# A change to a kernel

A Trainium2 kernel in Tile. Each change is traced through the code before it is run; then its result is given, and at the end why.

## The inputs

From the reference program:

~~~python
D_MODEL = 1024
BATCH = 1
SEQ = 1024
DEPTH = 1
DEC_BATCH = 1
DEC_SEQ = 64
PAST_LEN = 512
CHUNK = 64
HEAD_DIM = 64
D_MIX = D_MODEL
FOX_HEADS = 8
FOX_W = FOX_HEADS * HEAD_DIM
POOL_GROUPS = 4
POOL_W = D_MIX // 4
POOL_GC = POOL_W // POOL_GROUPS
POOL_WINDOWS = (2, 4, 8, 16)
POOL_STATE = max(POOL_WINDOWS) - 1
MEM_HEADS = 4
MEM_W = MEM_HEADS * HEAD_DIM
MEM_TOKENS = 256
QBLK = 128
EPS = 1e-6
NEG = -1e30
SCALE = HEAD_DIM ** -0.5
IN_SIZES = (FOX_W, FOX_W, FOX_W, FOX_W, FOX_HEADS, POOL_W, POOL_W, MEM_W, MEM_W)
IN_SPLITS = tuple(int(i) for i in np.cumsum(IN_SIZES)[:-1])
D_IN = int(sum(IN_SIZES))
kernel_name = "hymba_fox_pool_mem_stream_step"
_drawn_inputs = setup_inputs
def setup_inputs(seed: int = 0) -> dict:
    key = jax.random.key(seed)
    ks = jax.random.split(key, 20)
    nrm = jax.random.normal
    f32 = jnp.float32
    return {
        "x_prompt": nrm(ks[0], (BATCH, SEQ, D_MODEL), f32),
        "x_sample": nrm(ks[1], (DEC_BATCH, DEC_SEQ, D_MODEL), f32),
        "mem_prompt": nrm(ks[2], (BATCH, MEM_TOKENS, D_MODEL), f32),
        "cache_fox_k": nrm(ks[3], (DEPTH, DEC_BATCH, PAST_LEN, FOX_HEADS, HEAD_DIM), f32),
        "cache_fox_v": nrm(ks[4], (DEPTH, DEC_BATCH, PAST_LEN, FOX_HEADS, HEAD_DIM), f32),
        "cache_fox_logf": jax.nn.log_sigmoid(3.0 + nrm(ks[5], (DEPTH, DEC_BATCH, PAST_LEN, FOX_HEADS), f32)),
        "cache_mem_k": nrm(ks[6], (DEPTH, DEC_BATCH, MEM_TOKENS, MEM_HEADS, HEAD_DIM), f32),
        "cache_mem_v": nrm(ks[7], (DEPTH, DEC_BATCH, MEM_TOKENS, MEM_HEADS, HEAD_DIM), f32),
        "state_pool": nrm(ks[8], (DEPTH, DEC_BATCH, POOL_STATE, POOL_W), f32),
        "g_norm": 1.0 + 0.02 * nrm(ks[9], (DEPTH, D_MODEL), f32),
        "w_in": nrm(ks[10], (DEPTH, D_MODEL, D_IN), f32) * D_MODEL ** -0.5,
        "b_f": jax.random.uniform(ks[11], (DEPTH, FOX_HEADS), f32, 1.0, 5.0),
        "w_pool": nrm(ks[12], (DEPTH, POOL_GROUPS, POOL_GC, POOL_GC), f32) * POOL_GC ** -0.5,
        "pool_scale": 0.5 + 0.1 * nrm(ks[13], (DEPTH, POOL_W), f32),
        "g_mem": 1.0 + 0.02 * nrm(ks[14], (DEPTH, D_MODEL), f32),
        "w_mem_kv": nrm(ks[15], (DEPTH, D_MODEL, 2 * MEM_W), f32) * D_MODEL ** -0.5,
        "w_out": nrm(ks[16], (DEPTH, D_MIX, D_MODEL), f32) * D_MIX ** -0.5,
        "g_final": 1.0 + 0.02 * nrm(ks[17], (D_MODEL,), f32),
    }
def setup_inputs(seed=0):
    import zlib
    import numpy as np
    out = dict(_drawn_inputs(seed))
    spreads = {}
    factors = {'cache_fox_logf': 5.678,
     'state_pool': 5.649,
     'g_norm': 2.824,
     'g_mem': 2.884,
     'g_final': 2.862}
    for name, (base, spread) in spreads.items():
        noise = np.random.default_rng([zlib.crc32(name.encode()), seed]).standard_normal(out[name].shape)
        drawn = base * np.exp(spread * noise) if base else spread * noise
        out[name] = __import__('jax').numpy.asarray(drawn.astype(out[name].dtype))
    for name, factor in factors.items():
        out[name] = (out[name] * factor).astype(out[name].dtype)
    return out
~~~

## The kernel

This version passes the check below. Parts that the changes do not touch are left out, as marked.

~~~python
from contextlib import ExitStack
import concourse.bass as bass
import concourse.tile as tile
from concourse import mybir
from concourse._compat import with_exitstack
F32 = mybir.dt.float32
F32R = mybir.dt.float32r
BF16 = mybir.dt.bfloat16
AF = mybir.ActivationFunctionType
ALU = mybir.AluOpType
AX = mybir.AxisListType
P = 128
D = 1024
KT = 8
NPR = 1024
NSA = 64
NT = NPR + NSA
PAST = 512
HD = 64
MEM = 256
EPS = 1e-6
SCALE = HD ** -0.5
BIG = 3.0e38
MARGIN = 0.4
HB = 1
WARM = 10
CH = [(0, 256), (256, 512), (768, 320)]
LAST = (2, 1, 0)
NQ = NT + NSA
TQ, TK, TGF, TU, TGP, TQM, TGM = 0, 4, 8, 12, 14, 16, 18
class Op:
    __slots__ = (
        "eng", "fn", "args", "kw", "dur", "lat", "port", "mode", "table", "succ", "npred", "ready",
        "level", "seq", "start", "end", "bytes", "rank", "ways",
    )
class Planner:
    ENG = ("tensor", "vector", "scalar", "gpsimd", "sync")
    OUTS = ("out", "accum_out")
    def __init__(self, nc, tc):
        self.nc, self.tc = nc, tc
        self.ops = []
        self.acc = {}
        self.slots = {}
        self.alloc = {}
        self.users = {}
        self.home = {}
        self.free = {e: 0.0 for e in self.ENG}
        self.lock = {"vector": 0.0, "gpsimd": 0.0}
        self.mode = self.table = None
        self.dma = [0.0] * 16
        for e in self.ENG:
            setattr(self, e, _Eng(self, e))
    def tile(self, pool, shape, dtype, tag=None, name=None, bufs=None):
        kw = {} if bufs is None else {"bufs": bufs}
        t = pool.tile(shape, dtype, tag=tag or name, name=name, **kw)
        self.home[t.tensor.name] = pool.name
        key = (pool.name, tag or name)
        n = pool.bufs if bufs is None else bufs
        ring = self.slots.setdefault(key, [])
        ring.append(t.tensor.name)
        if len(ring) > n:
            self.alloc[t.tensor.name] = ring[-n - 1]
        return t
    @staticmethod
    def box(ap):
        t = ap.tensor
        if bass.MemoryType.PSUM in str(ap.space):
            return t.name, 0, P, 0, 1 << 30
        row = 1
        for d in list(t.shape)[1:]:
            row *= d
        lo = hi = ap.offset
        for step, n in ap.ap:
            hi += step * (n - 1)
        p0, p1 = lo // row, hi // row
        if p0 == p1:
            return t.name, p0, p0, lo % row, hi % row
        hf = lo % row + sum(s * (n - 1) for s, n in ap.ap if s < row)
        return t.name, p0, p1, lo % row, min(hf, row - 1)
    def add(self, eng, fn, args, kw):
        op = Op()
        op.eng, op.fn, op.args, op.kw = eng, fn, args, kw
        op.seq, op.succ, op.npred, op.ready, op.level = len(self.ops), [], 0, 0.0, 0.0
        op.mode = op.table = op.start = op.bytes = None
        op.port = False
        aps = [(i == 0, a) for i, a in enumerate(args)] + [(k in self.OUTS, a) for k, a in kw.items()]
        aps = [(w, a) for w, a in aps if hasattr(a, "tensor")]
        writes = [a for w, a in aps if w]
        reads = [a for w, a in aps if not w]
        self.cost(op, writes, reads)
        homes = {self.home.get(a.tensor.name) for a in writes + reads}
        into = {self.home.get(a.tensor.name) for a in writes}
        urgent = into & {"ps", "pt", "po"} if eng == "tensor" else "pp" in homes or "wp" in into
        op.rank = -1 if urgent else 0
        preds = set()
        for w, a in aps:
            name, p0, p1, f0, f1 = self.box(a)
            hist = self.acc.setdefault(name, [])
            keep = []
            for h in hist:
                hw, q0, q1, g0, g1, o = h
                hit = q0 <= p1 and p0 <= q1 and g0 <= f1 and f0 <= g1
                if hit and (w or hw) and o is not op:
                    preds.add(o)
                if not (w and hit and p0 <= q0 and q1 <= p1 and f0 <= g0 and g1 <= f1) or o is op:
                    keep.append(h)
            keep.append((w, p0, p1, f0, f1, op))
            self.acc[name] = keep
            self.users.setdefault(name, []).append(op)
        for o in preds:
            self.link(o, op)
        self.ops.append(op)
        return op
    @staticmethod
    def link(o, op):
        if o.start is not None:
            op.ready = max(op.ready, o.end + o.lat)
        elif op not in o.succ:
            o.succ.append(op)
            op.npred += 1
    def cost(self, op, writes, reads):
        size = lambda a: a.free_size()
        sb = lambda a: bass.MemoryType.PSUM not in str(a.space) and bass.MemoryType.DRAM not in str(a.space)
        n = size(writes[0]) if writes else 1
        e, fn = op.eng, op.fn
        op.lat = 0.10
        if e == "tensor":
# ... lines 128 to 132 left out
            f32 = lhs.dtype == F32
            if fn == "transpose" or op.kw.get("is_transpose"):
                op.dur = max(0.108 * cols / 128, 0.00085 * n)
            elif f32:
                op.dur = 2 * max(0.108 * cols / 128, 0.0009 * n)
            else:
                op.dur = max(0.108, 0.008 + 0.000435 * n)
            op.lat = 0.25
        elif fn == "dma_start":
            run = min(a.ap[-1][1] if a.ap[-1][0] == 1 else 1 for a in (writes[0], reads[0]))
            total = 1
            for d in writes[0].shape:
                total *= d
            slow = [next((c for _, c in a.ap if c > 1), 1) for a in (writes[0], reads[0])]
            op.ways = max(k for k in range(1, 17) if not any(c % k for c in slow))
            op.dur = 0.5
            op.bytes = total / run / op.ways * (0.009 + 4 * run / 27300)
            op.lat = 4.0 + op.bytes
        elif e == "vector":
            if fn in ("tensor_tensor_reduce", "tensor_reduce"):
                n = size(reads[0])
            one = fn in ("tensor_scalar", "tensor_copy")
            fast = one and all(sb(a) for a in writes + reads)
            op.dur = 0.2 + 0.00054 * n if fast else 0.15 + 0.00104 * n
            if "accum_out" in op.kw:
                op.dur += 0.08
            wide = [a for a in reads if a.free_size() > 1 or n == 1]
            op.port = fast and n > 8 or sum(sb(a) for a in wide) > 1
        elif e == "scalar":
# ... lines 162 to 171 left out
    def flush(self, margin):
# ... lines 173 to 183 left out
        for op in reversed(ops):
            op.level = max([s.level for s in op.succ], default=0.0) + op.dur + op.lat
        waiting = {e: [o for o in ops if o.eng == e and not o.npred] for e in self.ENG}
        lock = self.lock
        done = []
        while len(done) < len(ops):
# ... lines 190 to 220 left out
            for s in op.succ:
                same = s.eng == e and op.bytes is None
                gap = 0.0 if same else op.lat
                if s.eng == "tensor" and not same:
                    gap += margin
                s.ready = max(s.ready, op.end + gap)
                s.npred -= 1
                if s.npred == 0:
                    waiting[s.eng].append(s)
        done.sort(key=lambda o: o.start)
        with self.tc.manual_schedule():
# ... lines 232 to 234 left out
class _Eng:
    def __init__(self, plan, eng):
        self._plan, self._eng = plan, eng
    def __getattr__(self, fn):
        return lambda *a, **k: self._plan.add(self._eng, fn, a, k)
class _Pool:
    def __init__(self, plan, pool):
        self._plan, self._pool = plan, pool
    def tile(self, shape, dtype, tag=None, name=None, bufs=None):
        return self._plan.tile(self._pool, shape, dtype, tag, name, bufs)
# ... lines 245 to 251 left out
):
    nc = Planner(tc.nc, tc)
    PSUM = bass.MemoryType.PSUM
    def pool(name, bufs, space=None, to=ctx):
        kw = {} if space is None else {"space": space}
        return _Pool(nc, to.enter_context(tc.tile_pool(name=name, bufs=bufs, **kw)))
    cp = pool("cp", 1)
    dram = pool("dram", 1, bass.MemoryType.DRAM)
    pp, ps, pt, po = (pool(n, 2, PSUM) for n in ("pp", "ps", "pt", "po"))
    big = pool("big", 1)
    wp = pool("wp", 2)
    rp = pool("rp", 5)
    uid = [0]
    done = set()
    def nm(s):
        uid[0] += 1
        return f"{s}_{uid[0]}"
    def pst():
        return ps.tile([P, 512], F32, tag="s", name=nm("s"))
    def ptt():
        return pt.tile([P, 512], F32, tag="pt", name=nm("pt"))
    def ppt():
        return pp.tile([P, 512], F32, tag="pp", name=nm("pp"))
    def row(name):
        return rp.tile([P, 512], F32, tag="row", name=nm(name))
    def otile():
        return po.tile([P, 512], F32, tag="o", name=nm("o"))
    def mm(out, lhsT, rhs, start, stop):
        nc.tensor.matmul(out, lhsT=lhsT, rhs=rhs, start=start, stop=stop)
    def half(par):
        return slice(64 * par, 64 * par + 64), slice(64 - 64 * par, 128 - 64 * par)
    qd = [dram.tile([4 * HD, 2, NQ], F32, name=f"qd{j}") for j in range(6)]
    kd = [dram.tile([4 * HD, NT + PAST], F32, name=f"kd{j}") for j in range(4)]
    md = [dram.tile([4 * HD, 2 * MEM], F32, name=f"md{j}") for j in range(2)]
    gated = [
        [dram.tile([r, n], F32, name=f"gated{r}_{t0}") for t0, n in CH] for r in (768, 256)
    ]
    catd = [dram.tile([D, 256 if c < 4 else NSA], F32, name=f"catd{c}") for c in range(5)]
    rsd = dram.tile([5, 24, P], F32, name="rsd")
    gpd = dram.tile([160, P], F32, name="gpd")
    gsd = dram.tile([40, P], F32, name="gsd")
    st = ExitStack()
    sp = pool("sp", 1, to=st)
    def cload(name, src, shp, eng=None, pool=cp):
        t = pool.tile(shp, F32, name=name)
        if eng is not None:
            eng.dma_start(t, src)
        return t
    gn_s = cload("gn_s", gn, [P, KT], nc.scalar, pool=sp)
    gm_s = cload("gm_s", None, [P, KT], pool=sp)
    ident = cload("ident", ident_d, [P, P])
    bf_s = cload("bf_s", None, [P, 8], pool=sp)
# ... lines 304 to 308 left out
    ones1 = cp.tile([P, 1], F32, name="ones1")
    nc.vector.memset(ones1, 1.0)
    onesm = sp.tile([P, P], F32, name="onesm")
    nc.vector.memset(onesm, 1.0)
    zt = sp.tile([P, 9, 8], F32, name="zt")
    nc.vector.memset(zt, 0.0)
    zall = sp.tile([P, 25, 8], F32, name="zall")
    nc.gpsimd.memset(zall, 0.0)
    lfs = zall[:, 20:25, :]
    rcol = cp.tile([P, 12], F32, name="rcol")
    wm = sp.tile([P, 512], BF16, name="wm")
    nc.vector.memset(wm, 0.0)
    warm = otile()
    for _ in range(WARM):
        mm(warm, wm[:, :P], wm, True, True)
    sq0 = sp.tile([P, 1], F32, name="sq0")
    nc.scalar.activation(sq0, ones1, AF.Sqrt)
    def xset(s):
        return [
            big.tile([P, KT, n], F32R, tag=f"x{s}{c}", name=f"x{s}{c}")
            for c, (_, n) in enumerate(CH)
        ]
    xhi = xset("h")
    xlo = xset("l")
    def quarter_ms(out, ss):
        nc.vector.tensor_scalar(out, ss, 0.25 / D, 0.25 * EPS, op0=ALU.mult, op1=ALU.add)
    def rsqrt(out, ms, pool):
        m, n = ms.shape
        t = pool.tile([P, 4], F32, tag="rsb", name=nm("rt"))[:m, :n]
        nc.scalar.activation(t, ms, AF.Sqrt)
        nc.vector.reciprocal(out, t)
        if n == 1:
            nc.vector.scalar_tensor_tensor(out, out, ms, t, op0=ALU.mult, op1=ALU.add)
        else:
            nc.vector.tensor_tensor(out, out, ms, op=ALU.mult)
            nc.vector.tensor_tensor(out, out, t, op=ALU.add)
        nc.vector.reciprocal(out, out)
    WC = 1056
    def split_w(raw, n, a, eng=None, pool=None):
        hi = (pool or wp).tile([P, WC], F32R, tag="whi", name=nm("whi"))
        lo = (pool or wp).tile([P, WC], F32R, tag="wlo", name=nm("wlo"))
        nc.scalar.copy(hi[:, :n], raw[:, :n])
        step = n if eng else 512
        for c in range(0, n, step):
            e = slice(c, c + step)
            (eng or nc.gpsimd).tensor_tensor(lo[:, e], raw[:, e], hi[:, e], op=ALU.subtract)
        v = lambda t: t[:, :n].rearrange("p (a b) -> p a b", a=a)
        return v(hi), v(lo)
    def nat(pool):
        return pool.tile([P, D], F32, tag="nat", name=nm("nat"), bufs=3)
    def load_w(src, a, b, eng=None, pool=None, rpool=None):
        raw = nat(rpool) if rpool else wp.tile([P, D], F32, tag="wr", name=nm("wr"), bufs=1)
        nc.sync.dma_start(raw[:, : a * b].rearrange("p (a b) -> p a b", a=a), src)
        return split_w(raw, a * b, a, eng, pool)
    def load_v(g, a, wpool_, rpool, steps=(4,), hi_eng=None, lo_eng=None):
        gw = 264 if g == 0 else 256
        raw = rpool.tile([P, WC], F32, tag="wr", name=nm("wr"), bufs=3)[:, : 4 * gw]
        hi = wpool_.tile([P, WC], F32R, tag="whi", name=nm("whi"))[:, : 4 * gw]
        lo = wpool_.tile([P, WC], F32R, tag="wlo", name=nm("wlo"))[:, : 4 * gw]
# ... lines 368 to 380 left out
    def mm3(acc, trip, n):
        for i, (l, r) in enumerate(trip):
            mm(acc, l, r, i == 0, i == n - 1)
    def split_g(raw, g_s, n, hi, lo, ks=range(KT)):
        for k in ks:
            nc.scalar.activation(hi(k), raw[:, k, :n], AF.Copy, scale=g_s[:, k : k + 1])
            nc.vector.scalar_tensor_tensor(
                lo(k), raw[:, k, :n], g_s[:, k : k + 1], hi(k), op0=ALU.mult, op1=ALU.subtract
            )
    def rstd(pool, src, n, col):
        nt = (n + P - 1) // P
        ss = pool.tile([P, 4], F32, tag="ss4", name=nm("ss4"))
# ... lines 393 to 405 left out
        ms = pool.tile([P, 4], F32, tag="rsa", name=nm("ms"))[:, :nt]
# ... lines 407 to 409 left out
    def vacc():
        vt_n[0] += 1
        return (ppt, pst, ppt, pst, otile, ptt, pst)[vt_n[0] % 7]()
# ... lines 413 to 453 left out
    rb = cp.tile([P, NT], F32, name="rb")
    def bcast(dst, cols):
        acc = pst()
        n = 0
        for col, m in cols:
            nc.tensor.transpose(
                acc[:, n : n + m], rcol[:m, col : col + 1].to_broadcast([m, P]), ident[:m, :m]
            )
            n += m
        nc.vector.tensor_copy(dst, acc[:, :n])
    def f_chain1(fp):
        z = zt.rearrange("p a b -> p (a b)")
        t = {}
        for nme in ("az", "e", "l", "mn", "r"):
            t[nme] = fp.tile([P, 72], F32, tag="fc" + nme, name=nm("fc"), bufs=1)
# ... lines 469 to 486 left out
        tall = fp.tile([P, 25, 8], F32, tag="tall", name="tall", bufs=1)
# ... lines 488 to 497 left out
    def f_chain2(tall):
        gps = pst()
        f = lambda t: t.rearrange("p a b -> p (a b)")
        mm(gps[:, :200], onesm, f(tall), True, False)
        mm(gps[:, :200], tri, f(zall), False, True)
        return gps
# ... lines 504 to 510 left out
        gt = ptt()
# ... lines 512 to 521 left out
    def proj_chunk(w, evac, ci):
        wh, wl = w
        t0, n = CH[ci]
        acc = ppt()
        trip = []
        for k in range(KT):
            xh, xl = xhi[ci][:, k, :], xlo[ci][:, k, :]
            trip += [(wh[:, k, :], xh), (wh[:, k, :], xl), (wl[:, k, :], xh)]
        mm3(acc[:, :n], trip, 24)
        evac(acc, ci, t0, n)
    wq = {}
    def get_w(tidx):
        if tidx not in wq:
            wq[tidx] = load_w(wt[tidx], KT, P)
        return wq[tidx]
    def proj(tidx, evac):
        w = get_w(tidx)
        for ci in range(3):
            proj_chunk(w, evac, ci)
            next(side[0], None)
    side = [iter(())]
    def proj2(t1, e1, t2, e2):
        we = [(get_w(t), e) for t, e in ((t1, e1), (t2, e2))]
        for ci in LAST:
            for w, e in we:
                proj_chunk(w, e, ci)
    def halves():
        return rp.tile([P, 2, NQ], F32R, tag="hl", name=nm("hl"), bufs=HB)
    def split(hl, src, c0, n):
        hi, lo = hl[:, 0, c0 : c0 + n], hl[:, 1, c0 : c0 + n]
        nc.scalar.copy(hi, src)
        nc.gpsimd.tensor_tensor(lo, src, hi, op=ALU.subtract)
    def q_tile(j):
        hl = halves()
        def f(acc, ci, t0, n):
            t = row("qr")
            nc.vector.scalar_tensor_tensor(
                t[:, :n], acc[:, :n], SCALE, rb[:, t0 : t0 + n], op0=ALU.mult, op1=ALU.mult
            )
            if ci == 2:
                nc.vector.tensor_copy(t[:, n : n + NSA], t[:, n - NSA : n])
            for a, b, c in ((0, 512, 0), (512, NPR, P), (NPR, NQ, -512)):
                a, b = max(a, t0), min(b, t0 + n + (NSA if ci == 2 else 0))
                if a < b:
                    split(hl, t[:, a - t0 : b - t0], a + c, b - a)
            if ci == 2:
                for r in range(4):
                    nc.sync.dma_start(qd[j][r * HD : r * HD + HD], hl[r // 2 :: 2].bitcast(F32))
        return f
    def store_k(dst, hl, c0, n):
        for r in range(4):
            nc.sync.dma_start(
                dst[r * HD : r * HD + HD, c0 : c0 + n], hl[r // 2 :: 2, r % 2, :n].bitcast(F32)
            )
    def small_halves():
        return sp.tile([P, 2, 512], F32R, tag="hm", name=nm("hm"), bufs=2)
    def cache_k(dst, src, j, c0, n):
        raw = sp.tile([P, 512], F32, tag="ck", name=nm("ck"))
        nc.sync.dma_start(raw[:, :n], src[j * P : j * P + P, :])
        hl = small_halves()
        split(hl, raw[:, :n], 0, n)
        store_k(dst[j], hl, c0, n)
    def k_tile(j):
        hl = halves()
        def f(acc, ci, t0, n):
            t = row("kr")
            nc.vector.tensor_tensor(t[:, :n], acc[:, :n], rb[:, t0 : t0 + n], op=ALU.mult)
            nc.sync.dma_start(kT_o[j * P : j * P + P, t0 : t0 + n], t[:, :n])
            split(hl, t[:, :n], t0, n)
            if ci == 2:
                store_k(kd[j][:, :], hl[:, :, :NPR], 0, NPR)
                store_k(kd[j][:, :], hl[:, :, NPR:], NPR + PAST, NSA)
        return f
    def gate_tile(r0):
        def f(acc, ci, t0, n):
            t = row("gr")
            nc.vector.tensor_tensor(t[:, :n], acc[:, :n], rb[:, t0 : t0 + n], op=ALU.mult)
            th = row("gt")
            nc.scalar.activation(th[:, :n], t[:, :n], AF.Tanh, scale=0.5)
            nc.vector.scalar_tensor_tensor(
                t[:, :n], th[:, :n], 1.0, t[:, :n], op0=ALU.add, op1=ALU.mult
            )
            g, r = divmod(r0, 768)
            nc.sync.dma_start(gated[g][ci][r : r + P, :n], t[:, :n])
        return f
    with st:
        xp = pool("xp", 2, to=st)
        xTr = xT.rearrange("(k p) t -> p k t", p=P)
        ws = {0: [], 1: []}
        sx = xp.tile([P, KT, P], F32R, tag="sx", name="sx", bufs=1)
        def load_x(ci):
            t0, n = CH[ci]
            raw = xp.tile([P, KT, 512], F32, tag="xr", name=f"xr{ci}", bufs=2)
            steps = (2, 2, 2, 2) if ci == 2 else (4, 4)
            for i, step in enumerate(steps):
                a = sum(steps[:i])
                nc.sync.dma_start(raw[:, a : a + step, :n], xTr[:, a : a + step, t0 : t0 + n])
                if ci == 2:
                    if a % 4 == 0:
                        gen = load_v(0, a // 4, wp, xp, (2, 2), None, (nc.vector, nc.gpsimd)[a // 4])
                        ws[0].append(next(gen))
                    else:
                        next(gen)
# ... lines 625 to 631 left out
        def load_r(ci):
            t0, n = CH[ci]
            rstd(xp, xn[t0 : t0 + n], n, t0 // P)
        def proj_v(ci):
            t0, n = CH[ci]
            ts = range(t0 // P, (t0 + n + P - 1) // P)
            for g in (0, 1):
                if ci == 2 and g == 0:
                    v_tiles(g, ts, ws[g])
                else:
                    for t in ts:
                        v_tiles(g, [t], ws[g])
            bcast(rb[:, t0 : t0 + n], [(t, P if t < 8 else NSA) for t in ts])
        def load_c():
            nc.sync.dma_start(ident, ident_d)
            nc.sync.dma_start(bf_s, bf.unsqueeze(0).to_broadcast([P, 8]))
        def load_w1():
            for a in (0, 1):
                ws[1].append(next(load_v(1, a, xp, xp, (4,), (None, nc.vector)[a])))
        load_x(2)
        load_c()
# ... lines 653 to 657 left out
        for ci in (0, 1):
# ... lines 659 to 666 left out
        for j in range(4):
            cache_k(kd, ckT, j, NPR, PAST)
        for j in range(2):
            cache_k(md, cmkT, j, MEM, MEM)
        rbm = xp.tile([P, MEM], F32, tag="rbm", name="rbm", bufs=1)
        mhl = xp.tile([P, KT, 512], F32R, tag="xr", name="mhl", bufs=2)
# ... lines 673 to 721 left out
    ap_ = pool("ap", 2)
    def small(shape, tag):
        return ap_.tile(shape, F32, tag=tag, name=nm(tag), bufs=6)
    def split_v(dst, src, par):
        a, b = half(par)
        nc.scalar.copy(dst[:, :, a], src)
        nc.gpsimd.tensor_tensor(dst[:, :, b], src, dst[:, :, a], op=ALU.subtract)
    def load_q(j, par):
        out = []
        for tag, c0, n in (("qa", 0, 512 + P), ("qb", 512 + P, 512)):
            q = ap_.tile([P, 2, n], F32R, tag=tag, name=nm(tag), bufs=1)
            nc.sync.dma_start(q.bitcast(F32), qd[j][par * P : par * P + P, :, c0 : c0 + n])
            out.append(q)
        return out
    def q_part(q, c):
        t = q[c in (2, 3)]
        c0, n = ((0, 256), (256, 256), (0, 256), (256, 256), (512, P))[c]
        return t[:, 0, c0 : c0 + n], t[:, 1, c0 : c0 + n]
    def score(out, q, qs, kst, ks0, n):
        mm(out, q[0][:, qs], kst[:, ks0 : ks0 + n], True, False)
        mm(out, q[1][:, qs], kst[:, ks0 : ks0 + n], False, True)
    def nbt(n):
        tag, w = ("nb", 512) if n <= 512 else ("nc", NPR)
        return ap_.tile([P, w], F32, tag=tag, name=nm(tag))
    def ptile(n=1024):
        tag, w, bufs = ("P", 512, 4) if n <= 512 else ("Q", 1024, 3)
        return ap_.tile([P, w], F32, tag=tag, name=nm(tag), bufs=bufs)
    def softmax_tail(Pt, m, rows, n, rs, src=None):
        nc.scalar.activation(
            Pt[:rows, :n], Pt[:rows, :n] if src is None else src, AF.Exp, bias=m,
            scale=-1.0 if src is None else 1.0, accum_out=rs[:rows],
        )
    rsum = ap_.tile([P, 5, 24], F32, name="rsum_all", bufs=1)
    def rs_col(c, head, i=0):
        return rsum[:, c, 12 * i + head : 12 * i + head + 1]
    def store_rinv(c):
        m, n = (P, 24) if c < 4 else (NSA, 12)
        ri = small([P, 24], "rinv")
        nc.vector.reciprocal(ri[:m, :n], rsum[:m, c, :n])
        tp = ptt()
        nc.tensor.transpose(tp[:n, :m], ri[:m, :n], ident[:m, :m])
        rt = row("rt")
        nc.vector.tensor_copy(rt[:n, :m], tp[:n, :m])
        nc.sync.dma_start(rsd[c, :n, :m], rt[:n, :m])
    def pt_split(src, a, b):
        hi = ap_.tile([P, 512], F32R, tag="phi", name=nm("phi"))
        lo = ap_.tile([P, 512], F32R, tag="plo", name=nm("plo"))
        nc.scalar.copy(hi[:, a:b], src[:, a:b])
        nc.vector.tensor_tensor(lo[:, a:b], src[:, a:b], hi[:, a:b], op=ALU.subtract)
        return hi, lo
    def finish(acc, par, row0, t0, n):
        r, o = half(par)
        rows = slice(row0 + 64 * par, row0 + 64 * par + 64)
        t = ap_.tile([P, 256], F32, tag="ot", name=nm("ot"))
        nc.scalar.copy(t[r, :n], acc[o, :n])
        cat = ap_.tile([P, 256], F32, tag="cat", name=nm("cat"), bufs=3)
        nc.vector.tensor_tensor(cat[r, :n], acc[r, :n], t[r, :n], op=ALU.add)
        nc.sync.dma_start(catd[t0 // 256][rows, :n], cat[r, :n])
    def fox_load(h):
        par = h % 2
        rows = slice(64 * h, 64 * h + 64)
        ks = ap_.tile([P, NT + PAST], F32R, tag="ks", name=nm("ks"))
        nc.sync.dma_start(ks.bitcast(F32), kd[h // 2][par * P : par * P + P, :])
        vs = ap_.tile([P, 8, P], F32R, tag="vs", name=nm("vs"))
        raw = ap_.tile([P, 13, HD], F32, tag="vraw", name=nm("vraw"), bufs=1)
# ... lines 787 to 792 left out
    def fox_unit(h, c, ks, vs, q):
# ... lines 794 to 797 left out
        r0 = 8 * c * (c + 1) + h * (2 * c + 2)
# ... lines 799 to 802 left out
        bm = ap_.tile([P, P], F32, tag="bm", name=nm("bm"))
# ... lines 804 to 879 left out
    def sample_pv(Pt, nt, raw, v0, par, row0):
        pc = ap_.tile([P, 320], F32, tag="pc", name=nm("pc"), bufs=1)
# ... lines 882 to 899 left out
        g = ap_.tile([P, NSA], F32, tag="og", name=nm("og"))
        nc.scalar.copy(g[HD:], acc[HD:, :NSA])
        nc.sync.dma_start(catd[4][rows, :], g[HD:])
    def mem_load(h):
        par = h % 2
        rows = slice(64 * h, 64 * h + 64)
        km = ap_.tile([P, NT + PAST], F32R, tag="ks", name=nm("km"))
        nc.sync.dma_start(km[:, : 2 * MEM].bitcast(F32), md[h // 2][par * P : par * P + P, :])
        vm = ap_.tile([P, 8, P], F32R, tag="vs", name=nm("vm"))
        raw = ap_.tile([P, 13, HD], F32, tag="vraw", name=nm("vraw"), bufs=1)
        nc.sync.dma_start(raw[:, 0:2, :], mv_o[:, rows].rearrange("(t p) c -> p t c", p=P))
        nc.sync.dma_start(raw[:, 2:4, :], cmv[:, rows].rearrange("(t p) c -> p t c", p=P))
        split_v(vm[:, 0:2], raw[:, 0:2], par)
        return km, vm, raw, load_q(4 + h // 2, par)
# ... lines 914 to 936 left out
        hl = pt_split(tp, 0, 512)
# ... lines 938 to 958 left out
    UW = 15 + NPR + 15 + NSA
    US = 15 + NPR + 15
    UT = {}
    def u_tile(t):
        u = ap_.tile([P, UW], F32, tag="u", name=nm("u"), bufs=1)
        UT[t] = u
        nc.gpsimd.memset(u[:, 0:15], 0.0)
        nc.sync.dma_start(u[:, 15 + NPR : US], spT[t * P : t * P + P, :])
        def f(acc, ci, t0, n):
            n1 = min(n, NPR - t0)
            nc.vector.tensor_tensor(
                u[:, 15 + t0 : 15 + t0 + n1], acc[:, :n1], rb[:, t0 : t0 + n1], op=ALU.mult
            )
            if ci == 2:
                nc.vector.tensor_tensor(u[:, US:UW], acc[:, n1:n], rb[:, NPR:], op=ALU.mult)
                nc.sync.dma_start(uT_o[t * P : t * P + P, 0:15], u[:, NPR : 15 + NPR])
                nc.sync.dma_start(uT_o[t * P : t * P + P, 15:30], u[:, UW - 15 : UW])
        return f
    PM = [(i, 256, i) for i in range(0, NPR, 256)] + [(15 + NPR, NSA, NPR)]
    def pool_mix(t):
        u = UT[t]
        wr = ap_.tile([P, P], F32, tag="wpr", name=nm("wpr"), bufs=1)
        wh = ap_.tile([P, P], F32R, tag="wph", name=nm("wph"), bufs=1)
        wl = ap_.tile([P, P], F32R, tag="wpl", name=nm("wpl"), bufs=1)
        nc.sync.dma_start(wr, wpool[t])
        nc.scalar.copy(wh, wr)
        nc.vector.tensor_tensor(wl, wr, wh, op=ALU.subtract)
        al, up = slice(0, P), slice(64, P)
        for a, n, c0 in PM:
            s1, s2 = (ap_.tile([P, 272], F32, tag=g, name=nm(g), bufs=1) for g in ("s1", "s2"))
            hi = ap_.tile([P, 256], F32R, tag="po", name=nm("ph"))
            lo = ap_.tile([P, 256], F32R, tag="pl", name=nm("pl"), bufs=1)[:, :n]
            w = n + 15
            def step(dst, sr, sh, rows, valid, base=0):
                nc.gpsimd.tensor_tensor(
                    dst[rows, valid + sh : w], sr[rows, base + valid + sh : base + w],
                    sr[rows, base + valid : base + w - sh], op=ALU.add,
                )
                return valid + sh
            v1 = step(s1, u, 1, al, 0, a)
            if t == 0:
                step(s2, s1, 2, up, v1)
            else:
                v2 = step(s2, s1, 2, al, v1)
                v3 = step(s1, s2, 4, al, v2)
                step(s2, s1, 8, up, v3)
            x0 = a + 15
            for r, s in ((slice(0, 64), s1), (up, s2)):
                if c0 == 0:
                    f = small([P, 16], "fix")
                    nc.vector.tensor_tensor(f[r], s[r, 15:31], icnt[r, t, :], op=ALU.mult)
                nc.vector.scalar_tensor_tensor(
                    s1[r, 15:w], s[r, 15:w], winv[r, t : t + 1], u[r, x0 : x0 + n],
                    op0=ALU.mult, op1=ALU.subtract,
                )
                if c0 == 0:
                    nc.vector.tensor_tensor(s1[r, 15:31], f[r], u[r, x0 : x0 + 16], op=ALU.subtract)
            nc.scalar.copy(hi[:, :n], s1[:, 15:w])
            nc.vector.tensor_tensor(lo, s1[:, 15:w], hi[:, :n], op=ALU.subtract)
            acc = ppt()
            mm(acc[:, :n], wh, hi[:, :n], True, False)
            mm(acc[:, :n], wh, lo, False, False)
            mm(acc[:, :n], wl, hi[:, :n], False, True)
            g = ap_.tile([P, 256], F32, tag="po", name=nm("po"))
            nc.scalar.activation(g[:, :n], acc[:, :n], AF.Copy, scale=psc_s[:, t : t + 1])
            rows = slice(512 + t * P, 512 + t * P + P)
            b = c0
            while b < c0 + n:
                e = min(b // 256 * 256 + 256, c0 + n)
                nc.sync.dma_start(
                    catd[b // 256][rows, b % 256 : b % 256 + e - b], g[:, b - c0 : e - c0]
                )
                b = e
            yield
    def out_prep(t):
        m = P if t < 8 else NSA
        ci = 0 if t < 2 else 1 if t < 6 else 2
        o, oc = t * P - CH[ci][0], t % 2 * P
        kv = lambda x: x[:, :D].rearrange("p (k t) -> p k t", k=KT)
        hk = lambda x, w: x[:, : w * m].rearrange("p (k t) -> p k t", k=w)
        ch = kv(wp.tile([P, WC], F32R, tag="whi", name=nm("chi")))
        if t < 8:
            cl = kv(wp.tile([P, WC], F32R, tag="wlo", name=nm("clo")))
        else:
            cl = ch[:, :, m:]
        w = 512 // m
        rt = ptile()[:, : 6 * m].rearrange("p (k t) -> p k t", k=6)
        for par in (0, 1):
            nc.sync.dma_start(
                rt[64 * par : 64 * par + 64],
                rsd[min(t // 2, 4)].rearrange("(i k a) t -> i a k t", i=2, a=2)[
                    t % 2, par, :, :m
                ].unsqueeze(0).to_broadcast([64, 6, m]),
            )
        for a in range(0, KT, w):
            ct, gt = hk(ptile(512), w), hk(ptile(512), w)
            nc.sync.dma_start(
                ct, catd[t // 2][a * P : (a + w) * P, oc : oc + m].rearrange("(k p) t -> p k t", p=P)
            )
            for g, e0, e1 in ((0, 0, 6), (1, 6, 8)):
                b0, b1 = max(a, e0), min(a + w, e1)
                if b0 < b1:
                    nc.sync.dma_start(
                        gt[:, b0 - a : b1 - a, :],
                        gated[g][ci][(b0 - e0) * P : (b1 - e0) * P, o : o + m].rearrange(
                            "(k p) t -> p k t", p=P
                        ),
                    )
            ks = slice(a, a + w)
            for b0, b1, o0 in ((0, 4, 0), (6, 8, 2)):
                b0, b1 = max(a, b0), min(a + w, b1)
                if b0 < b1:
                    c_ = ct[:, b0 - a : b1 - a, :]
                    nc.vector.tensor_tensor(c_, c_, rt[:, b0 - o0 : b1 - o0, :], op=ALU.mult)
            nc.gpsimd.tensor_tensor(ct, ct, gt, op=ALU.mult)
            nc.scalar.activation(ch[:, ks, :m], ct, AF.Copy, scale=0.5)
            nc.vector.scalar_tensor_tensor(
                cl[:, ks, :m], ct, 0.5, ch[:, ks, :m], op0=ALU.mult, op1=ALU.subtract
            )
        return ch, cl
    order = (8, 0, 1, 2, 3, 4, 5, 6, 7)
    prep = {}
    gfb = []
    wi = [0]
    whi, wlo = [None] * 3, [None] * 3
    def load_wout():
        gfb.append(ap_.tile([P, UW], F32, tag="u", name="gfb", bufs=1)[:, :D])
        nc.sync.dma_start(gfb[0], gfin.unsqueeze(0).to_broadcast([P, D]))
        for ci in LAST:
            c, w = ((2, 256), (0, 512), (1, 256))[ci]
            kk = 1024 // w
            n = CH[ci][1]
            c0 = (0, 512, 768)[c]
            a = big.tile([P, KT, n], F32R, tag=f"xh{ci}", name=f"wh{c}")
            b = big.tile([P, KT, n], F32R, tag=f"xl{ci}", name=f"wl{c}")
            for i, k0 in enumerate(range(0, KT, kk)):
                raw = ptile() if i % 2 else wp.tile([P, D], F32, tag="wr", name=nm("wr"), bufs=1)
                raw = raw.rearrange("p (k c) -> p k c", k=kk)
                nc.sync.dma_start(
                    raw,
                    wout[k0 * P : (k0 + kk) * P, c0 : c0 + w].rearrange("(k p) c -> p k c", p=P),
                )
                ks = slice(k0, k0 + kk)
                nc.scalar.copy(a[:, ks, :w], raw)
                eng, parts = (nc.gpsimd, 2) if (wi[0] + i) % 3 else (nc.vector, 1)
                for p in range(parts):
                    z = slice(p * kk // parts, (p + 1) * kk // parts)
                    d = slice(k0 + z.start, k0 + z.stop)
                    eng.tensor_tensor(b[:, d, :w], raw[:, z], a[:, d, :w], op=ALU.subtract)
            whi[c], wlo[c] = a, b
            wi[0] += KT // kk
    def out_tile(t):
        m = P if t < 8 else NSA
        c = slice(t * P, t * P + m)
        if t not in prep:
            prep[t] = out_prep(t)
        xt_ = ap_.tile([P, NT + PAST], F32, tag="ks", name=nm("xt"))[:, :D]
        nc.sync.dma_start(xt_[:m], xn[c, :])
        xt = [xt_[:, :512], xt_[:, 512:]]
        ch, cl = prep[t]
        end = t == order[-1]
        ss = small([P, 4], "ss")
        xg = ptile() if end else None
        if end:
            steps = [(0, 0, 0, 512, True), (1, 1, 0, 256, True), (2, 2, 0, 256, True)]
        else:
            steps = [(1, 2, 256, 256, False), (0, 0, 0, 512, True), (1, 1, 0, 256, True)]
        accs = {}
        prev = None
        for pi, pc, o, w, full in steps:
            if pi not in accs:
                accs[pi] = ppt() if pi < 2 else pst()
            acc = accs[pi]
            trip = []
            for k in range(KT):
                trip += [(ch[:, k, :], whi[pc][:, k, :w]), (ch[:, k, :], wlo[pc][:, k, :w])]
                if t < 8:
                    trip.append((cl[:, k, :], whi[pc][:, k, :w]))
            mm3(acc[:, o : o + w], trip, len(trip))
            if not full:
                continue
            n = w if end else 512
            c0 = (0, 512, 768)[pi]
            x_ = xt[min(pi, 1)][:m, (0, 0, 256)[pi] : (0, 0, 256)[pi] + n]
            if t == 8:
                tt_ = row("ysl")
                nc.scalar.copy(tt_[:m], acc[m:, :])
                nc.vector.tensor_tensor(x_, tt_[:m], x_, op=ALU.add)
            nc.vector.tensor_tensor(x_, acc[:m, :n], x_, op=ALU.add)
            sp_ = ss[:m, pi : pi + 1]
            sq = nbt(512)
            nc.scalar.activation(sq[:m, :n], x_, AF.Square, accum_out=sp_)
            if prev is None:
                quarter_ms(sp_, sp_)
            else:
                nc.vector.scalar_tensor_tensor(
                    sp_, sp_, 0.25 / D, prev, op0=ALU.mult, op1=ALU.add
                )
            prev = sp_
            if end:
                nc.vector.tensor_tensor(xg[:, c0 : c0 + n], x_, gfb[0][:m, c0 : c0 + n], op=ALU.mult)
        r = small([P, 1], "fr")
        rsqrt(r[:m], ss[:m, pi : pi + 1], ap_)
        for nh in (0, 1):
            cols = slice(nh * 512, nh * 512 + 512)
            if not end:
                nc.vector.scalar_tensor_tensor(
                    xt[nh][:m], xt[nh][:m], r[:m], gfb[0][:m, cols], op0=ALU.mult, op1=ALU.mult
                )
                nc.sync.dma_start(y_o[c, cols], xt[nh][:m])
            elif nh:
                nc.vector.tensor_scalar(xg[:, cols], xg[:, cols], r, None, op0=ALU.mult)
                nc.sync.dma_start(y_o[c, cols], xg[:, cols])
            else:
                nc.scalar.activation(xg[:, cols], xg[:, cols], AF.Copy, scale=r)
                nc.scalar.dma_start(y_o[c, cols], xg[:, cols])
    def project(name):
        kind, j = name[:-1], int(name[-1])
        if name in done:
            return
        done.add(name)
        if kind == "q":
            proj(TQ + j, q_tile(j))
        elif kind == "k":
            proj(TK + j, k_tile(j))
        elif kind == "gf":
            proj(TGF + j, gate_tile(j * P))
        elif kind == "qm":
            proj(TQM + j, q_tile(4 + j))
        elif kind == "u":
            proj(TU + j, u_tile(j))
        elif kind == "gp":
            proj(TGP + j, gate_tile(512 + j * P))
        else:
            proj2(TGM, gate_tile(768), TGM + 1, gate_tile(768 + P))
    def group(hs):
        st = []
        for kind, h in hs:
            if kind == "f":
                project(f"q{h // 2}")
                project(f"k{h // 2}")
                st.append((kind, h) + fox_load(h))
            else:
                project(f"qm{h // 2}")
                st.append((kind, h) + mem_load(h))
        last = hs[-1] == ("f", 7)
        for kind, h, a, b, r, q in st:
            (fox_sample if kind == "f" else mem_sample)(h, a, r, q)
        if last:
            store_rinv(4)
        for c in range(4):
            for kind, h, a, b, r, q in st:
                (fox_unit if kind == "f" else mem_unit)(h, c, a, b, q)
            if last:
                store_rinv(c)
# ... lines 1214 to 1217 left out
    for name in plan.split("|"):
        head, fill = name.split(":")
        group([(head[0], int(head[1]))])
        for x in fill.split():
            project(x)
            if x[0] == "u":
                side[0] = pool_mix(int(x[1]))
    for _ in side[0]:
        pass
    load_wout()
    for t in order:
        out_tile(t)
    nc.flush(MARGIN)
def _layout(inp):
    import numpy as np
    f = {k: np.asarray(v) for k, v in inp.items()}
    c = np.ascontiguousarray
    x = np.concatenate([f["x_prompt"][0], f["x_sample"][0]], axis=0)
    w = f["w_in"][0]
    mix = np.arange(P).reshape(2, HD).T.ravel()
    def pairs(m):
        return m.reshape(-1, 2, HD, m.shape[1]).transpose(0, 2, 1, 3).reshape(m.shape)
    def col_tile(m, a):
        return m[:, a : a + P].reshape(KT, P, P).transpose(1, 0, 2)
    def wide(m, a, n):
        return m[:, a : a + n].reshape(KT, P, n).transpose(1, 0, 2)
    o_q, o_k, o_v, o_gf, o_z, o_u, o_gp, o_qm, o_gm = 0, 512, 1024, 1536, 2048, 2056, 2312, 2568, 2824
    starts = (
# ... lines 1246 to 1248 left out
    )
    wp = np.zeros((2, P, P), np.float32)
    for g in range(4):
        a = 64 * (g % 2)
        wp[g // 2, a : a + 64, a : a + 64] = f["w_pool"][0, g]
    wmkv = f["w_mem_kv"][0]
    win = np.array([2, 4, 8, 16])
# ... lines 1256 to 1259 left out
    return {
# ... lines 1261 to 1267 left out
        "spT": c(f["state_pool"][0, 0].T),
        "gn": c(f["g_norm"][0].reshape(KT, P).T),
        "wt": c(np.stack(
            [col_tile(w, a)[:, :, mix if a < o_v or o_qm <= a < o_gm else slice(None)] for a in starts]
        )),
        "wv0": c(np.concatenate([wide(w, o_v, 256), wide(w, o_z, 8)], axis=2)),
        "wv1": c(wide(w, o_v + 256, 256)),
        "bf": c(f["b_f"][0]),
        "wpool": wp,
        "psc": c(f["pool_scale"][0].reshape(2, P).T),
        "gm": c(f["g_mem"][0].reshape(KT, P).T),
        "wmk": c(np.stack([col_tile(wmkv, a)[:, :, mix] for a in (0, P)])),
        "wmv": c(wide(wmkv, 256, 256)),
# ... lines 1281 to 1288 left out
_OUTS = [(NT, D), (512, NT), (NT, 512), (NT, 8), (256, MEM), (MEM, 256), (256, 30)]
def kernel(**inputs):
# ... lines 1291 to 1296 left out
    for name, a in lay.items():
        arrays[f"in_{name}_dram"] = a
        args.append(
            nc.dram_tensor(
# ... lines 1301 to 1303 left out
    for i, shape in enumerate(_OUTS):
        args.append(nc.dram_tensor(f"out_{i}_dram", shape, F32, kind="ExternalOutput").ap())
# ... lines 1306 to 1326 left out
~~~

## The check

Each version is built for the chip and then run in the instruction-level simulator with its race detector on. The run must end, and the outputs must be finite and agree with the reference within bounds. A version can fail by a data race, a semaphore race, a deadlock, NaN or inf, wrong values, a read of memory that it has not written, or a refusal by the build. The simulator fills memory that was never written with NaN and refuses most reads of bytes that still belong to an earlier tile. Tile gives a tile its slot at its first write; tiles of one tag take their slots in the order in which the code first writes them, while other ready work may be reordered; a deadlock over slots is found when the kernel is built.

## Change 1, to the kernel above

~~~diff
--- before.py
+++ after.py
@@ -47,6 +47,7 @@
         self.free = {e: 0.0 for e in self.ENG}
         self.lock = {"vector": 0.0, "gpsimd": 0.0}
         self.mode = self.table = None
+        self.calm = self.boost = False
         self.dma = [0.0] * 16
         for e in self.ENG:
             setattr(self, e, _Eng(self, e))
@@ -91,7 +92,7 @@
         homes = {self.home.get(a.tensor.name) for a in writes + reads}
         into = {self.home.get(a.tensor.name) for a in writes}
         urgent = into & {"ps", "pt", "po"} if eng == "tensor" else "pp" in homes or "wp" in into
-        op.rank = -1 if urgent else 0
+        op.rank = -1 if self.boost or urgent and not self.calm else 0
         preds = set()
         for w, a in aps:
             name, p0, p1, f0, f1 = self.box(a)
@@ -283,9 +284,7 @@
     qd = [dram.tile([4 * HD, 2, NQ], F32, name=f"qd{j}") for j in range(6)]
     kd = [dram.tile([4 * HD, NT + PAST], F32, name=f"kd{j}") for j in range(4)]
     md = [dram.tile([4 * HD, 2 * MEM], F32, name=f"md{j}") for j in range(2)]
-    gated = [
-        [dram.tile([r, n], F32, name=f"gated{r}_{t0}") for t0, n in CH] for r in (768, 256)
-    ]
+    gated = [dram.tile([768, n], F32, name=f"gated_{t0}") for t0, n in CH]
     catd = [dram.tile([D, 256 if c < 4 else NSA], F32, name=f"catd{c}") for c in range(5)]
     rsd = dram.tile([5, 24, P], F32, name="rsd")
     gpd = dram.tile([160, P], F32, name="gpd")
@@ -592,17 +591,18 @@
                 store_k(kd[j][:, :], hl[:, :, :NPR], 0, NPR)
                 store_k(kd[j][:, :], hl[:, :, NPR:], NPR + PAST, NSA)
         return f
-    def gate_tile(r0):
+    def gate_tile(r0, kept=None):
         def f(acc, ci, t0, n):
             t = row("gr")
             nc.vector.tensor_tensor(t[:, :n], acc[:, :n], rb[:, t0 : t0 + n], op=ALU.mult)
             th = row("gt")
             nc.scalar.activation(th[:, :n], t[:, :n], AF.Tanh, scale=0.5)
+            out = t[:, :n] if kept is None else kept[:, t0 : t0 + n]
             nc.vector.scalar_tensor_tensor(
-                t[:, :n], th[:, :n], 1.0, t[:, :n], op0=ALU.add, op1=ALU.mult
-            )
-            g, r = divmod(r0, 768)
-            nc.sync.dma_start(gated[g][ci][r : r + P, :n], t[:, :n])
+                out, th[:, :n], 1.0, t[:, :n], op0=ALU.add, op1=ALU.mult
+            )
+            if kept is None:
+                nc.sync.dma_start(gated[ci][r0 : r0 + P, :n], out)
         return f
     with st:
         xp = pool("xp", 2, to=st)
@@ -1036,13 +1036,26 @@
         o, oc = t * P - CH[ci][0], t % 2 * P
         kv = lambda x: x[:, :D].rearrange("p (k t) -> p k t", k=KT)
         hk = lambda x, w: x[:, : w * m].rearrange("p (k t) -> p k t", k=w)
-        ch = kv(wp.tile([P, WC], F32R, tag="whi", name=nm("chi")))
+        spare = order.index(t) % 3 == 2
+        if spare:
+            ch = ap_.tile([P, KT, P], F32R, tag="vs", name=nm("chi"))
+        else:
+            ch = kv(wp.tile([P, WC], F32R, tag="whi", name=nm("chi")))
         if t < 8:
-            cl = kv(wp.tile([P, WC], F32R, tag="wlo", name=nm("clo")))
+            if spare:
+                cl = ap_.tile([P, KT, P], F32R, tag="vs", name=nm("clo"))
+            else:
+                cl = kv(wp.tile([P, WC], F32R, tag="wlo", name=nm("clo")))
         else:
             cl = ch[:, :, m:]
         w = 512 // m
-        rt = ptile()[:, : 6 * m].rearrange("p (k t) -> p k t", k=6)
+        if order.index(t) % 2:
+            rt = ap_.tile([P, 2, 512 + P], F32, tag="qa", name=nm("rt"), bufs=1)
+            rt = rt.rearrange("p a b -> p (a b)")
+        else:
+            rt = ap_.tile([P, 13, HD], F32, tag="vraw", name=nm("rt"), bufs=1)
+            rt = rt.rearrange("p a b -> p (a b)")
+        rt = rt[:, : 6 * m].rearrange("p (k t) -> p k t", k=6)
         for par in (0, 1):
             nc.sync.dma_start(
                 rt[64 * par : 64 * par + 64],
@@ -1055,22 +1068,25 @@
             nc.sync.dma_start(
                 ct, catd[t // 2][a * P : (a + w) * P, oc : oc + m].rearrange("(k p) t -> p k t", p=P)
             )
-            for g, e0, e1 in ((0, 0, 6), (1, 6, 8)):
-                b0, b1 = max(a, e0), min(a + w, e1)
-                if b0 < b1:
-                    nc.sync.dma_start(
-                        gt[:, b0 - a : b1 - a, :],
-                        gated[g][ci][(b0 - e0) * P : (b1 - e0) * P, o : o + m].rearrange(
-                            "(k p) t -> p k t", p=P
-                        ),
-                    )
+            e1 = min(a + w, 6)
+            nc.sync.dma_start(
+                gt[:, : e1 - a, :],
+                gated[ci][a * P : e1 * P, o : o + m].rearrange("(k p) t -> p k t", p=P),
+            )
             ks = slice(a, a + w)
             for b0, b1, o0 in ((0, 4, 0), (6, 8, 2)):
                 b0, b1 = max(a, b0), min(a + w, b1)
                 if b0 < b1:
                     c_ = ct[:, b0 - a : b1 - a, :]
                     nc.vector.tensor_tensor(c_, c_, rt[:, b0 - o0 : b1 - o0, :], op=ALU.mult)
-            nc.gpsimd.tensor_tensor(ct, ct, gt, op=ALU.mult)
+            c_ = ct[:, : e1 - a, :]
+            nc.gpsimd.tensor_tensor(c_, c_, gt[:, : e1 - a, :], op=ALU.mult)
+            if a + w > 6:
+                for i in (0, 1):
+                    c_ = ct[:, 6 - a + i, :]
+                    nc.gpsimd.tensor_tensor(
+                        c_, c_, kept[0][:, i, t * P : t * P + m], op=ALU.mult
+                    )
             nc.scalar.activation(ch[:, ks, :m], ct, AF.Copy, scale=0.5)
             nc.vector.scalar_tensor_tensor(
                 cl[:, ks, :m], ct, 0.5, ch[:, ks, :m], op0=ALU.mult, op1=ALU.subtract
@@ -1092,7 +1108,9 @@
             a = big.tile([P, KT, n], F32R, tag=f"xh{ci}", name=f"wh{c}")
             b = big.tile([P, KT, n], F32R, tag=f"xl{ci}", name=f"wl{c}")
             for i, k0 in enumerate(range(0, KT, kk)):
-                raw = ptile() if i % 2 else wp.tile([P, D], F32, tag="wr", name=nm("wr"), bufs=1)
+                raw = (
+                    nbt(NPR) if i % 2 else wp.tile([P, D], F32, tag="wr", name=nm("wr"), bufs=1)
+                )
                 raw = raw.rearrange("p (k c) -> p k c", k=kk)
                 nc.sync.dma_start(
                     raw,
@@ -1127,7 +1145,8 @@
         prev = None
         for pi, pc, o, w, full in steps:
             if pi not in accs:
-                accs[pi] = ppt() if pi < 2 else pst()
+                ring = (ppt, pst, ptt, otile)[order.index(t) % 4]
+                accs[pi] = ring() if pi < 2 else (pst if ring is ppt else ppt)()
             acc = accs[pi]
             trip = []
             for k in range(KT):
@@ -1172,6 +1191,7 @@
             else:
                 nc.scalar.activation(xg[:, cols], xg[:, cols], AF.Copy, scale=r)
                 nc.scalar.dma_start(y_o[c, cols], xg[:, cols])
+    kept = []
     def project(name):
         kind, j = name[:-1], int(name[-1])
         if name in done:
@@ -1190,7 +1210,9 @@
         elif kind == "gp":
             proj(TGP + j, gate_tile(512 + j * P))
         else:
-            proj2(TGM, gate_tile(768), TGM + 1, gate_tile(768 + P))
+            gm_t = rp.tile([P, 2, NQ], F32, tag="hl", name="gmg", bufs=HB)
+            kept.append(gm_t)
+            proj2(TGM, gate_tile(0, gm_t[:, 0]), TGM + 1, gate_tile(0, gm_t[:, 1]))
     def group(hs):
         st = []
         for kind, h in hs:
@@ -1224,6 +1246,10 @@
                 side[0] = pool_mix(int(x[1]))
     for _ in side[0]:
         pass
+    nc.calm = True
+    nc.boost = False
+    prep[8] = out_prep(8)
+    nc.boost = False
     load_wout()
     for t in order:
         out_tile(t)
~~~

### Trace

1. Hunks in order.
- Planner gains `calm` and `boost`, and `op.rank` reads them. No memory is touched.
- `gated` becomes one list of three DRAM tiles `[768, n]`. The 256-row set is gone.
- `gate_tile(r0, kept=None)` either stores to `gated[ci]` or writes into `kept[:, t0 : t0 + n]`.
- `out_prep`: on every third tile `ch` and `cl` move to tag `vs`. `rt` moves from tag `Q` to `qa` or `vraw`.
- `out_prep`: the gate load covers row blocks 0 to 5. Blocks 6 and 7 multiply from `kept[0]`.
- `load_wout`: odd staging tiles use `nbt(NPR)` (tag `nc`) in place of `ptile()`.
- `out_tile`: PSUM accumulators rotate over `pp`, `ps`, `pt`, `po`.
- `project`: the memory gate allocates `gm_t` under tag `hl` (HB = 1).
- `prep[8]` is built before `load_wout`, with `calm` true and `boost` false.

2. Rank. `op.rank = -1 if self.boost or urgent and not self.calm else 0` parses as boost or (urgent and not calm). The attributes are set in `__init__` before any `add`. `boost` is never true in the printed lines, so ranks are unchanged until the tail, where they are 0. `add` still collects predecessors from `acc`, whatever the rank. The body of `flush` is partly left out, but only priority among ready work changes here.

3. `gated` rows. Forget gates call `gate_tile(j * P)`, with TGF = 8 and TU = 12, so j is 0 to 3 and rows are 0 to 511. Pool gates use 512 and 640, ending at 768. All fit. The memory gate passes `kept`, so it stores nothing there. Does `out_prep` still read a row that nobody writes?
- t = 0, m = 128, w = 4. At a = 0, `e1` = 4: rows 0:512 go into `gt[:, :4]`. At a = 4, `e1` = 6: rows 512:768 go into `gt[:, :2]`.
- t = 8, m = 64, w = 8. At a = 0, `e1` = 6: rows 0:768 go into `gt[:, :6]`, with o = 1024 - 768 = 256 and columns 256:320 of the 320-wide tile.
The multiply uses `gt[:, : e1 - a, :]`, exactly what was loaded, so the unwritten rest of `gt` is not read.

4. Blocks 6 and 7. For t < 8 the guard holds at a = 4 (8 > 6) and `6 - a + i` gives 2 and 3. For t = 8 it gives 6 and 7. The old rows 768 and 896 were blocks 6 and 7, from TGM and TGM + 1; these now go to `gm_t[:, 0]` and `gm_t[:, 1]`, indexed by the same i.

Columns: the writer covers 768:1088, 256:768 and 0:256 in the `LAST` order. The reader takes t*128 onward: 0:128 for t = 0, 512:640 for t = 4, 1024:1088 for t = 8. No query-style permutation is applied on either side. Columns 1088 to 1151 stay unwritten and are never read. The 0.5 of the gate is still applied once, in the `ch` and `cl` operations. GpSimd touches only SBUF here, which the Trainium skill permits; PSUM is not involved.

5. Is `kept[0]` present at the read? `kept = []` is a closure variable bound before `project` runs, and `out_prep` is first called after the plan loop. The old code also needed this gate projected by then. Inside `gate_tile`, the parameter of the same name hides the list, and `kept is None` selects correctly. The value written has shape `[P, n]` on both sides.

6. Lifetime of `gm_t`. Tag `hl` has one slot, also used by `halves()` in `q_tile` and `k_tile`. `gm_t` is held until the last `out_prep`. Would a q or k projection follow it? That would be a cycle: the later `hl` tile waits for `out_prep`, which waits for `catd` from that head. The plan string is not printed.

What is printed: `proj2` alone walks `for ci in LAST`, (2, 1, 0), the order in which `load_wout` reclaims `xh{ci}` and `xl{ci}`. That is the shape of a final projection. `store_rinv` runs only when `hs[-1] == ("f", 7)`, over columns that include the memory heads, so the group for head 7 comes last. Its q3 and k3 are already projected for head 6, and qm0 and qm1 precede it too. A memory gate in a late fill is therefore after every `hl` user. This rests on the code's shape rather than on the string, so it stays as residual risk. In the other direction, `gm_t`'s first write waits for the stores of the last `hl`, which do not need the gate.

7. Slot sizes and dtypes. `gm_t` is `[P, 2, 1152]` at 4 bytes, the same as `halves()`. `vs` is `[P, 8, 128]` on both sides and F32R, so matmul operands keep their dtype. `vraw` is 13*64 = 832 words, against 6*128 = 768 needed. `qa` is 2*640 = 1280 words, also enough. Tag `nc` is `[P, 1024]`; staging needs 4*256 or 2*512 = 1024. Whether `nc` was already in use lies in left-out lines of the attention units; the 1024-wide branch of `nbt` has no other printed purpose. No total can be formed.

8. Rings in the tail. `order.index(t) % 3 == 2` picks t = 1, 4, 7. Each takes both `vs` slots, one for `ch` and one for `cl`. t = 4 waits for the matmuls of t = 1, which do not depend on t = 4. Before that, both slots belonged to heads whose reads finish before `catd` is complete.

t = 8 is index 0: not spare, `ch` from `whi`, `cl = ch[:, :, m:]` on a 128-wide view, as the 128-row matmul needs. `rt` alternates `vraw` (t = 8, 1, 3, 5, 7) and `qa` (t = 0, 2, 4, 6), one slot each. From one `rt` to the next in a tag, reuse waits only for the previous tile's multiplies. No cycle.

9. Early `prep[8]`. It reads `rsd[4]`, `catd[4]`, `gated[2]` and `kept[0]`. All writers precede it in code: groups, fills and the exhausted `side[0]`. So `add` sees them as earlier writers of the same tensor names. Its `whi` slot waits for a projection's weights, not for `load_wout`. `out_tile(8)` finds it in `prep`, and the remaining tiles build theirs after it.

10. PSUM. Index 0 uses `pp`, 1 `ps`, 2 `pt`, 3 `po`, and 8 is `pp` again. A normal tile opens `accs[1]` then `accs[0]`: two slots of a two-slot ring. The last tile takes two from `pp` and `accs[2]` from `ps`. Could `start` on columns 0:256 of `accs[1]` spoil 256:512? By the Trainium skill's PSUM page, `first_mm` clears bits and not data; the 256:512 group is already finished and never accumulates again. The sums survive. Each tile has its own bank, and dependencies inside one are taken whole by `box`.

11. Weighing. Indices, shapes, written extents and tail rings agree. The riskiest new access is `kept[0][:, i, t * P : t * P + m]`, held in the single `hl` slot. Its bytes are closed by `kept[:, t0 : t0 + n]` over all three chunks, and its slot by `for ci in LAST` marking the last projection. Should the unprinted plan place a q or k projection later, a deadlock at build would come first. The forecast is a pass.

Verdict before the run: it passes the check (chance of passing: 80 in 100).

### Result

The version passed the check. It also gave the right result on a Trainium2 chip.

## Why change 1 passed

A near version read memory that it had not written, or went out of bounds:

~~~text
RuntimeError: Attempt to read data for sbuf tensor P_1430_2859 (id: 1062) accessed memory that's potentially conflicting with
  - P_1309_2730 (line 56, id: 966)
~~~

From that version to this one (the hunks that bear on the fault; 5 others are left out):

~~~diff
--- before.py
+++ after.py
@@ -1063,8 +1069,8 @@
                 ct, catd[t // 2][a * P : (a + w) * P, oc : oc + m].rearrange("(k p) t -> p k t", p=P)
             )
-            b1 = min(a + w, 6)
+            e1 = min(a + w, 6)
             nc.sync.dma_start(
-                gt[:, : b1 - a, :],
-                gated[ci][a * P : b1 * P, o : o + m].rearrange("(k p) t -> p k t", p=P),
+                gt[:, : e1 - a, :],
+                gated[ci][a * P : e1 * P, o : o + m].rearrange("(k p) t -> p k t", p=P),
             )
             ks = slice(a, a + w)
@@ -1074,9 +1080,12 @@
                     c_ = ct[:, b0 - a : b1 - a, :]
                     nc.vector.tensor_tensor(c_, c_, rt[:, b0 - o0 : b1 - o0, :], op=ALU.mult)
-            c_ = ct[:, : b1 - a, :]
-            nc.gpsimd.tensor_tensor(c_, c_, gt[:, : b1 - a, :], op=ALU.mult)
+            c_ = ct[:, : e1 - a, :]
+            nc.gpsimd.tensor_tensor(c_, c_, gt[:, : e1 - a, :], op=ALU.mult)
             if a + w > 6:
-                c_ = ct[:, 6 - a :, :]
-                nc.gpsimd.tensor_tensor(c_, c_, kept[0][:, :, t * P : t * P + m], op=ALU.mult)
+                for i in (0, 1):
+                    c_ = ct[:, 6 - a + i, :]
+                    nc.gpsimd.tensor_tensor(
+                        c_, c_, kept[0][:, i, t * P : t * P + m], op=ALU.mult
+                    )
             nc.scalar.activation(ch[:, ks, :m], ct, AF.Copy, scale=0.5)
             nc.vector.scalar_tensor_tensor(
~~~

The easiest place to break was the half-filled gate tile. At t = 0, a = 4, only `gt[:, :2]` is loaded; at t = 8, a = 0, only `gt[:, :6]`. The kept gate supplies blocks 6 and 7.

The passing version fixes that extent in `e1 = min(a + w, 6)` and uses it for both the load and `gt[:, : e1 - a, :]`.

The near version called it `b1`. Between its load and its multiply stands `for b0, b1, o0 in ((0, 4, 0), (6, 8, 2)):`, whose body runs `b0, b1 = max(a, b0), min(a + w, b1)`. For a = 4, w = 4 the last trip leaves `b1` = 8, so the multiply read `gt[:, :4]` with two blocks loaded. For t = 8 it read eight with six loaded. At a = 0, w = 4 it left 4, so nothing changed.

`ptile(512)` makes `gt` in tag `P`, four slots, so the unloaded blocks still held an earlier tile. The message names two `P` tiles, matching this; which t and a its read came from is not printed. The rule, a refused read of bytes that still belong to an earlier tile, comes from the check; the rebinding comes from the code.

The former kernel was safe because it loaded all blocks of `gt` in its `for g, e0, e1` loop.

The trace in hindsight. The forecast was right. Step 3 decided it: it counted the loaded blocks (4 and 2 for t = 0, 6 for t = 8) and closed the read with `gt[:, : e1 - a, :]`. It did not remark that a loop between load and multiply reuses `b1`, which is why the name matters. Step 6 rested on the unprinted plan for where the memory gate is projected, and step 7 left the earlier use of tag `nc` open. The run settles both for this build: it ended without a slot deadlock, and the space sufficed.

To carry over. When a tile becomes only partly loaded, recount its read extent at each later use, and check whether an inner Python loop has rebound the variable that bounds it.
